# A change to a kernel

A Trainium2 kernel in Tile. Each change is traced through the code before it is run; then its result is given, and at the end why.

## The reference

~~~python
import jax, jax.numpy as jnp
from jax import lax
import numpy as np
D_MODEL = 1024
BATCH = 1
SEQ = 2048
DEPTH = 1
CHUNK = 64
Q_BLOCK = 2 * CHUNK
HEAD_DIM = 64
MIX_WIDTH = D_MODEL
RWKV_WIDTH = MIX_WIDTH // 2
SB_WIDTH = MIX_WIDTH - RWKV_WIDTH
RWKV_HEADS = RWKV_WIDTH // HEAD_DIM
SB_HEADS = SB_WIDTH // HEAD_DIM
DECAY_LORA = 64
AAA_LORA = 64
GATE_LORA = 128
D_FF = 4 * D_MODEL
RMS_EPS = 1e-5
GN_EPS = 64e-5
RWKV_COLS = 3 * RWKV_WIDTH + DECAY_LORA + AAA_LORA + GATE_LORA
SB_COLS = 3 * SB_WIDTH
IN_COLS = RWKV_COLS + SB_COLS
kernel_name = "hybrid_rwkv7_stickbreak_block"
def _rmsnorm(x, g):
    xf = x.astype(jnp.float32)
    y = xf * lax.rsqrt(jnp.mean(xf * xf, axis=-1, keepdims=True) + RMS_EPS)
    return (y * g.astype(jnp.float32)).astype(x.dtype)
def _token_shift(p):
    return jnp.pad(p[:, :-1], ((0, 0), (1, 0), (0, 0)))
def _rwkv7_time_mix(p, mu, w0, w_decay_up, a0, w_aaa_up, w_gate_up, k_k, k_a, r_k, gn_w, gn_b):
    B, T, _ = p.shape
    H, dh = RWKV_HEADS, HEAD_DIM
    p = p + mu * (_token_shift(p) - p)
    W = RWKV_WIDTH
    splits = [W, 2 * W, 3 * W, 3 * W + DECAY_LORA, 3 * W + DECAY_LORA + AAA_LORA]
    r, k, v, xw, xa, xg = jnp.split(p, splits, axis=-1)
    w = -jax.nn.softplus(-(w0 + jnp.tanh(xw) @ w_decay_up)) - 0.5
    a = jax.nn.sigmoid(a0 + xa @ w_aaa_up)
    g = jax.nn.sigmoid(xg) @ w_gate_up
    def heads(t):
        return t.reshape(B, T, H, dh).astype(jnp.float32)
    r, w, k, v, a = heads(r), heads(w), heads(k), heads(v), heads(a)
    kk = k * k_k.reshape(H, dh).astype(jnp.float32)
    kk = kk / jnp.maximum(jnp.sqrt(jnp.sum(kk * kk, axis=-1, keepdims=True)), 1e-12)
    k = k * (1.0 + (a - 1.0) * k_a.reshape(H, dh).astype(jnp.float32))
    decay = jnp.exp(-jnp.exp(w))
    def step(S, inp):
        r_t, d_t, k_t, v_t, a_t, b_t = inp
        sa = jnp.einsum('bhvk,bhk->bhv', S, a_t)
        S = S * d_t[:, :, None, :] + sa[..., None] * b_t[:, :, None, :] + v_t[..., None] * k_t[:, :, None, :]
        return S, jnp.einsum('bhvk,bhk->bhv', S, r_t)
    def seq_first(t):
        return jnp.swapaxes(t, 0, 1)
    S0 = jnp.zeros((B, H, dh, dh), jnp.float32)
    xs = (seq_first(r), seq_first(decay), seq_first(k), seq_first(v), seq_first(-kk), seq_first(kk * a))
    _, y = lax.scan(step, S0, xs)
    y = jnp.swapaxes(y, 0, 1)
    mean = jnp.mean(y, axis=-1, keepdims=True)
    var = jnp.mean(jnp.square(y - mean), axis=-1, keepdims=True)
    y = (y - mean) * lax.rsqrt(var + GN_EPS) * gn_w.reshape(H, dh).astype(jnp.float32) + gn_b.reshape(H, dh).astype(jnp.float32)
    bonus = jnp.sum(r * k * r_k.astype(jnp.float32), axis=-1, keepdims=True) * v
    out = (y + bonus).reshape(B, T, RWKV_WIDTH) * g.astype(jnp.float32)
    return out.astype(p.dtype)
def _stick_breaking_attention(p, sb_gain):
    B, T, _ = p.shape
    H, dh = SB_HEADS, HEAD_DIM
    q, k, v = jnp.split(p, 3, axis=-1)
    def to_heads(t):
        return t.reshape(B, T, H, dh).transpose(0, 2, 1, 3)
    q, k, v = to_heads(q), to_heads(k), to_heads(v)
    scale = HEAD_DIM ** -0.5
    outs = []
    for blk in range(T // Q_BLOCK):
        start = blk * Q_BLOCK
        end = start + Q_BLOCK
        z = jnp.einsum('bhqd,bhkd->bhqk', q[:, :, start:end], k[:, :, :end]).astype(jnp.float32) * scale
        causal = jnp.arange(end)[None, :] < (start + jnp.arange(Q_BLOCK))[:, None]
        log_beta = jax.nn.log_sigmoid(z)
        log_keep = jnp.where(causal, log_beta - z, 0.0)
        log_a = log_beta + lax.cumsum(log_keep, axis=3, reverse=True) - log_keep
        att = jnp.where(causal, jnp.exp(log_a), 0.0)
        outs.append(jnp.einsum('bhqk,bhkd->bhqd', att.astype(v.dtype), v[:, :, :end]))
    o = jnp.concatenate(outs, axis=2).transpose(0, 2, 1, 3).astype(jnp.float32)
    o = o * lax.rsqrt(jnp.mean(o * o, axis=-1, keepdims=True) + RMS_EPS) * sb_gain.reshape(H, dh).astype(jnp.float32)
    return o.reshape(B, T, SB_WIDTH).astype(p.dtype)
def setup_inputs(seed: int = 0) -> dict:
    key = jax.random.key(seed)
    ks = jax.random.split(key, 21)
    n = jax.random.normal
    f32 = jnp.float32
    return {
        "x": n(ks[0], (BATCH, SEQ, D_MODEL), f32),
        "ln1_g": 1.0 + 0.02 * n(ks[1], (DEPTH, D_MODEL), f32),
        "w_in": n(ks[2], (DEPTH, D_MODEL, IN_COLS), f32) * D_MODEL ** -0.5,
        "tok_mu": jax.random.uniform(ks[3], (DEPTH, RWKV_COLS), f32),
        "w0": jax.random.uniform(ks[4], (DEPTH, RWKV_WIDTH), f32, -6.0, -1.0),
        "w_decay_up": n(ks[5], (DEPTH, DECAY_LORA, RWKV_WIDTH), f32) * 0.5 * DECAY_LORA ** -0.5,
        "a0": 0.1 * n(ks[6], (DEPTH, RWKV_WIDTH), f32),
        "w_aaa_up": n(ks[7], (DEPTH, AAA_LORA, RWKV_WIDTH), f32) * 0.5 * AAA_LORA ** -0.5,
        "w_gate_up": n(ks[8], (DEPTH, GATE_LORA, RWKV_WIDTH), f32) * GATE_LORA ** -0.5,
        "k_k": 0.85 + 0.05 * n(ks[9], (DEPTH, RWKV_WIDTH), f32),
        "k_a": 1.0 + 0.05 * n(ks[10], (DEPTH, RWKV_WIDTH), f32),
        "r_k": 0.1 * n(ks[11], (DEPTH, RWKV_HEADS, HEAD_DIM), f32),
        "gn_w": 1.0 + 0.02 * n(ks[12], (DEPTH, RWKV_WIDTH), f32),
        "gn_b": 0.02 * n(ks[13], (DEPTH, RWKV_WIDTH), f32),
        "sb_gain": 1.0 + 0.02 * n(ks[14], (DEPTH, SB_WIDTH), f32),
        "w_out": n(ks[15], (DEPTH, MIX_WIDTH, D_MODEL), f32) * MIX_WIDTH ** -0.5,
        "ln2_g": 1.0 + 0.02 * n(ks[16], (DEPTH, D_MODEL), f32),
        "w_up": n(ks[17], (DEPTH, D_MODEL, D_FF), f32) * D_MODEL ** -0.5,
        "w_down": n(ks[18], (DEPTH, D_FF, D_MODEL), f32) * 0.5 * D_FF ** -0.5,
        "lnf_g": 1.0 + 0.02 * n(ks[19], (D_MODEL,), f32),
    }
def reference(x, ln1_g, w_in, tok_mu, w0, w_decay_up, a0, w_aaa_up, w_gate_up, k_k, k_a, r_k,
              gn_w, gn_b, sb_gain, w_out, ln2_g, w_up, w_down, lnf_g):
    for l in range(DEPTH):
        h = _rmsnorm(x, ln1_g[l])
        p = h @ w_in[l]
        y_rwkv = _rwkv7_time_mix(p[..., :RWKV_COLS], tok_mu[l], w0[l], w_decay_up[l], a0[l],
                                 w_aaa_up[l], w_gate_up[l], k_k[l], k_a[l], r_k[l], gn_w[l], gn_b[l])
        y_sb = _stick_breaking_attention(p[..., RWKV_COLS:], sb_gain[l])
        x = x + jnp.concatenate([y_rwkv, y_sb], axis=-1) @ w_out[l]
        h = _rmsnorm(x, ln2_g[l])
        x = x + jnp.square(jax.nn.relu(h @ w_up[l])) @ w_down[l]
    return _rmsnorm(x, lnf_g)
_first_inputs = setup_inputs
def setup_inputs(seed=0):
    import zlib
    import numpy as np
    out = dict(_first_inputs(seed))
    spreads = {}
    factors = {'ln1_g': 2.93,
     'w_decay_up': 8.0,
     'a0': 4.336,
     'k_k': 3.642,
     'k_a': 3.353,
     'gn_w': 8.0,
     'gn_b': 8.0,
     'sb_gain': 5.301,
     'ln2_g': 5.735,
     'lnf_g': 2.844}
    for name, (base, spread) in spreads.items():
        noise = np.random.default_rng([zlib.crc32(name.encode()), seed]).standard_normal(out[name].shape)
        drawn = base * np.exp(spread * noise) if base else spread * noise
        out[name] = __import__('jax').numpy.asarray(drawn.astype(out[name].dtype))
    for name, factor in factors.items():
        out[name] = (out[name] * factor).astype(out[name].dtype)
    return out
_narrow_inputs = setup_inputs
def setup_inputs(seed=0):
    out = dict(_narrow_inputs(seed))
    wider = {'k_k': 5.69, 'gn_w': 5.6, 'gn_b': 5.51, 'sb_gain': 5.52, 'lnf_g': 3.21}
    for name, times in wider.items():
        mean = out[name].mean()
        out[name] = (mean + times * (out[name] - mean)).astype(out[name].dtype)
    return out
_drawn_inputs = setup_inputs
def setup_inputs(seed=0):
    import zlib
    import numpy as np
    out = dict(_drawn_inputs(seed))
    spreads = {}
    factors = {}
    for name, (base, spread) in spreads.items():
        noise = np.random.default_rng([zlib.crc32(name.encode()), seed]).standard_normal(out[name].shape)
        drawn = base * np.exp(spread * noise) if base else spread * noise
        out[name] = __import__('jax').numpy.asarray(drawn.astype(out[name].dtype))
    for name, factor in factors.items():
        out[name] = (out[name] * factor).astype(out[name].dtype)
    return out
~~~

## The kernel

This version passes the check below. Parts that the changes do not touch are left out, as marked.

~~~python
from contextlib import ExitStack
import numpy as np
import concourse.bass as bass
import concourse.tile as tile
from concourse import mybir
from concourse.masks import make_identity
F32 = mybir.dt.float32
F32R = mybir.dt.float32r
BF16 = mybir.dt.bfloat16
AF = mybir.ActivationFunctionType
ALU = mybir.AluOpType
PS = bass.MemoryType.PSUM
T, D, FF = 2048, 1024, 4096
def split_w(nc,pool,tag,src,shape,name,bufs=2,hi_eng='act',fbufs=None):
    wf=pool.tile(shape,F32,tag=tag+"f",name=name+"f",bufs=fbufs or bufs)
    nc.sync.dma_start(out=wf,in_=src)
    hi=pool.tile(shape,F32R,tag=tag+"h",name=name+"h",bufs=bufs)
    lo=pool.tile(shape,F32R,tag=tag+"l",name=name+"l",bufs=bufs)
    if hi_eng=='act': nc.scalar.copy(hi,wf)
    else: nc.vector.tensor_copy(out=hi,in_=wf)
    nc.gpsimd.tensor_tensor(out=lo,in0=wf,in1=hi.bitcast(F32),op=ALU.subtract)
    return hi,lo
def mm3(nc,ps,lh,ll,rh,rl,first,last):
    nc.tensor.matmul(ps,lhsT=lh,rhs=rh,start=first,stop=False)
    nc.tensor.matmul(ps,lhsT=lh,rhs=rl,start=False,stop=False)
    nc.tensor.matmul(ps,lhsT=ll,rhs=rh,start=False,stop=last)
def rstd_of(nc,pool,ssq,n,eps,consts,name,shape=[128,1],rt=""):
    ms=pool.tile(shape,F32,tag="ms"+rt,name="ms"+name,bufs=4)
    nc.gpsimd.tensor_scalar(ms,ssq,1.0/n,eps,ALU.mult,ALU.add)
    rs=pool.tile(shape,F32,tag="rs"+rt,name="rs"+name,bufs=4)
    nc.gpsimd.tensor_tensor(out=rs,in0=ms,in1=consts['mhalf'][:,0:1].to_broadcast(shape) if shape[1]>1 else consts['mhalf'][:,0:1],op=ALU.pow)
    return rs
def norm_T(nc,pool,psT,xt,gb,hT,tt,consts,name,tag='tr',bufs=1,inplace=False,jtag='junk',jbufs=1,xn=None):
    junk=pool.tile([128,1024],BF16,tag=jtag,name="junk"+name,bufs=jbufs)
    ssq=pool.tile([128,1],F32,tag="ssq",name="ssq"+name,bufs=4)
    nc.scalar.activation(junk,xt,AF.Square,accum_out=ssq)
    rs=rstd_of(nc,pool,ssq,D,1e-5,consts,name,rt='x')
    if inplace: xn=xt
    elif xn is None: xn=pool.tile([128,1024],F32,tag="xn",name="xn"+name,bufs=bufs)
# ... lines 40 to 42 left out
    for g in range(2):
        ps=psT.tile([128,4,128],F32,tag=tag,name=f"tr{name}{g}",bufs=2)
# ... lines 45 to 53 left out
def stage3(tc,consts,x,ys,w_out,g2,w_up,w_down,gf,gnw,gnb,gaincol,out,x2d,VB=1):
    yd,vrd,bond,gd,sbd=ys
    nc=tc.nc; V=nc.vector; P=nc.gpsimd; A=nc.scalar; TE=nc.tensor
    with ExitStack() as ctx:
        rctx=ExitStack()
        rp=rctx.enter_context(tc.tile_pool(name="s3r",bufs=1,reuse_waits="tile",side="right"))
        wol=rp.tile([128,8,1024],F32R,name="wol")
        gnwb=rp.tile([128,512],F32,name="gnw"); gnbb=rp.tile([128,512],F32,name="gnb")
        nc.sync.dma_start(out=gnwb,in_=gnw.to_broadcast([128,512]))
        nc.sync.dma_start(out=gnbb,in_=gnb.to_broadcast([128,512]))
        sp0=ctx.enter_context(tc.tile_pool(name="s3",bufs=1,reuse_waits="tile"))
        pp=ctx.enter_context(tc.tile_pool(name="p3",bufs=1,reuse_waits="tile",space=PS))
        hTs={}; accs={}
        def mixed(gt,sp,rp):
            n=f"{gt}"; rows=slice(128*gt,128*gt+128)
            yt=rp.tile([128,1024],F32,tag="yin",name="y3_"+n,bufs=2)
            vt=rp.tile([128,512],F32,tag="vin",name="v3_"+n,bufs=VB)
            gt_=rp.tile([128,512],F32,tag="gin",name="g3_"+n,bufs=VB)
            bo=rp.tile([128,8],F32,tag="bin",name="b3_"+n,bufs=2)
# ... lines 73 to 76 left out
            m=rp.tile([128,8],F32,tag="gm",name="gm"+n,bufs=2)
# ... lines 78 to 80 left out
            s=rp.tile([128,16],F32,tag="gs",name="gs"+n,bufs=2)
            for k in (1,0):
                sq=rp.tile([128,8,64],F32,tag="gsq",name=f"gsq{n}{k}",bufs=1)
# ... lines 84 to 96 left out
        def prep(half,tt,sp,rp):
            gt=half*8+tt
            yt=mixed(gt,sp,rp)
            xt=rp.tile([128,1024],F32,tag="xin",name=f"x3_{gt}",bufs=2)
            nc.sync.dma_start(out=xt,in_=x[128*gt:128*gt+128])
            yh=sp.tile([128,8,128],F32R,tag="yh",name=f"yh{gt}",bufs=2)
            yl=sp.tile([128,8,128],F32R,tag="yl",name=f"yl{gt}",bufs=2)
            for g in range(2):
                ps=pp.tile([128,4,128],F32,tag="tr",name=f"ytr{gt}{g}",bufs=2)
# ... lines 106 to 110 left out
        def outproj(half,tt,wo,ready):
            gt=half*8+tt; yh,yl,xt=ready
            dst=xt if half else accs[0][tt]
            pss=[pp.tile([128,512],F32,tag="dn",name=f"op{gt}{n}",bufs=3) for n in range(2)]
            for n,kt in [(n,kt) for n in range(2) for kt in range(8)]:
                mm3(nc,pss[n],yh[:,kt],yl[:,kt],wo[0][n][:,kt],wo[1][:,kt,512*n:512*n+512],kt==0,kt==7)
            for n in range(2):
                V.tensor_tensor(out=dst[:,512*n:512*n+512],in0=pss[n],in1=xt[:,512*n:512*n+512],op=ALU.add)
            if half==1: nc.sync.dma_start(out=x2d[128*tt:128*tt+128],in_=dst)
        g2b=sp0.tile([128,1024],F32,name="g2b"); nc.sync.dma_start(out=g2b,in_=g2.to_broadcast([128,1024]))
        def new_h(half,b):
            hTs[half,b]=[sp0.tile([128,8,512],F32R,tag=f"hT{b}{k}",name=f"hT{half}{b}{k}") for k in range(2)]
        def up(half,c,sp):
            gs=[]; ws=[]
            for f in range(2):
                ft=2*c+f
                gs.append([sp.tile([128,1024],F32R,tag=f"g{k}{f}",name=f"g{k}{half}{ft}",bufs=2) for k in "hl"])
                ws.append(split_w(nc,mw,"wu",w_up[ft],[128,8,128],f"wu{half}{ft}"))
            for f,b in ([(0,0),(1,0),(0,1),(1,1)] if c==0 else [(0,0),(0,1),(1,0),(1,1)]):
                wh,wl=ws[f]; gh,gl=gs[f]; n=f"{half}{2*c+f}{b}"; bl=slice(512*b,512*b+512)
                hT=hTs[half,b]
                ps=pp.tile([128,512],F32,tag="up",name="up"+n,bufs=3)
                for kt in range(8):
                    mm3(nc,ps,wh[:,kt],wl[:,kt],hT[0][:,kt],hT[1][:,kt],kt==0,kt==7)
                r=sp.tile([128,512],F32,tag="r",name="r"+n,bufs=2)
                A.activation(r,ps,AF.Relu)
                A.activation(gh[:,bl],r,AF.Square)
                m=sp.tile([128,512],F32,tag="m",name="m"+n,bufs=2)
# ... lines 139 to 141 left out
        def down(half,c,gs,sp,after=None):
            ws=[split_w(nc,sp,"wd",w_down[128*(2*c+f):128*(2*c+f)+128],[128,1024],f"wd{half}{2*c+f}",hi_eng='dve') for f in range(2)]
            for tt in range(8):
                for n in range(2):
                    ps=pp.tile([128,512],F32,tag="dn",name=f"dn{half}{c}{tt}{n}",bufs=3)
                    for f in range(2):
                        gh,gl=gs[f]; wh,wl=ws[f]
                        mm3(nc,ps,gh[:,128*tt:128*tt+128],gl[:,128*tt:128*tt+128],wh[:,512*n:512*n+512],wl[:,512*n:512*n+512],f==0,f==1)
                    a=accs[half][tt][:,512*n:512*n+512]
                    V.tensor_tensor(out=a,in0=a,in1=ps,op=ALU.add)
                if after: after(tt)
        def final(half,tt,sp):
            a=accs[half][tt]
            o=sp.tile([128,1024],F32,tag="xn",name=f"fo{half}{tt}",bufs=2)
            ssq=sp.tile([128,1],F32,tag="ssq",name=f"fssq{half}{tt}",bufs=4)
            A.activation(o,a,AF.Square,accum_out=ssq)
            rs=rstd_of(nc,sp,ssq,D,1e-5,consts,f"f{half}{tt}")
            V.scalar_tensor_tensor(out=o,in0=a,scalar=rs,in1=gfb,op0=ALU.mult,op1=ALU.mult)
            nc.sync.dma_start(out=out[1024*half+128*tt:1024*half+128*tt+128],in_=o)
        accs[0]=[sp0.tile([128,1024],F32,tag=f"acc{i}",name=f"acc0_{i}") for i in range(8)]
        mw=ctx.enter_context(tc.tile_pool(name="s3u",bufs=1,reuse_waits="tile"))
        with tc.tile_pool(name="s3w",bufs=1,reuse_waits="tile") as wp:
            new_h(0,0)
            wo=[[sp0.tile([128,8,512],F32R,tag=f"hT1{n}",name=f"wo{n}") for n in range(2)],None]
            wo[1]=wol
            for n,k in [(n,k) for n in range(2) for k in range(4)]:
                sl=slice(512*n,512*n+512); ks=slice(2*k,2*k+2)
                src=rp.tile([128,2,512],F32,tag="xin",name=f"wor{n}{k}",bufs=2)
# ... lines 170 to 179 left out
            def norm2(tt):
                if tt==4: new_h(0,1)
                norm_T(nc,wp,pp,accs[0][tt],g2b,hTs[0,tt//4],tt%4,consts,f"m0{tt}",xn=rp.tile([128,1024],F32,tag="xin",name=f"xnm0{tt}",bufs=2) if tt>4 else None)
# ... lines 183 to 190 left out
        gfb=ctx.enter_context(tc.tile_pool(name="s3g",bufs=1,reuse_waits="tile",side="right")).tile([128,1024],F32,name="gfb"); nc.sync.dma_start(out=gfb,in_=gf.to_broadcast([128,1024]))
        with tc.tile_pool(name="s3m",bufs=1,reuse_waits="tile") as mp:
            for c in range(16):
                gs=up(0,c,mp)
                if c==15:
                    for b in range(2):
                        new_h(1,b)
                        for tt in range(4):
                            xt=mp.tile([128,1024],F32,tag="xn",name=f"x2r{b}{tt}",bufs=2)
# ... lines 200 to 202 left out
            accs[1]=[sp0.tile([128,1024],F32,tag=f"acc{i}",name=f"acc1_{i}") for i in range(8)]
# ... lines 204 to 207 left out
def mk_consts(tc,cp):
    nc=tc.nc
    c={}
    c['ident']=cp.tile([128,128],F32,name="ident"); make_identity(nc,c['ident'])
    c['mhalf']=cp.tile([128,1],F32,name="mhalf"); nc.gpsimd.memset(c['mhalf'],-0.5)
    return c
def make_hT(nc,pool,pp,x,g1col,hT,b,consts):
    for tt in range(4):
        gt=4*b+tt
        xt=pool.tile([128,1024],F32,tag="xin",name=f"x1_{gt}",bufs=2)
        nc.sync.dma_start(out=xt,in_=x[128*gt:128*gt+128])
        norm_T(nc,pool,pp,xt,g1col,hT,tt,consts,f"i{gt}")
def inproj(nc,sp,pp,w_in,ct,hT,name,hi_eng='act',bufs=1,fb=1):
    wh,wl=split_w(nc,sp,"w",w_in[ct],[128,8,128],f"w{name}",bufs=2,hi_eng=hi_eng,fbufs=fb)
    ps=pp.tile([128,512],F32,tag="mm",name=f"ip{name}",bufs=bufs)
    for kt in range(8):
        mm3(nc,ps,wh[:,kt],wl[:,kt],hT[0][:,kt],hT[1][:,kt],kt==0,kt==7)
    return ps
def stage2(tc,consts,kd,qd,vd,sbd,cfg=None):
# ... lines 227 to 229 left out
    with ExitStack() as ctx:
        sp=ctx.enter_context(tc.tile_pool(name="s2",bufs=1,reuse_waits="tile"))
        pz=ctx.enter_context(tc.tile_pool(name="p2z",bufs=1,reuse_waits="tile",space=PS))
        pp=ctx.enter_context(tc.tile_pool(name="p2",bufs=1,reuse_waits="tile",space=PS,side="right"))
        NS=g['NS']
        ss=[]
        def loadq(h,p):
            Q=sp.tile([128,2,256],F32R,tag="Q",name=f"Q{h}{p}",bufs=g['QB'])
            for i in range(2):
                nc.sync.dma_start(out=Q[64*i:64*i+64].bitcast(F32),in_=qd[h][:,:,256*p:256*p+256].rearrange("k d t -> d k t"))
            return Q
        cnt=[0,0]
        def load(hp):
            r=[]
            for j in range(2):
                h=2*hp+j
                K=sp.tile([128,2048],F32R,tag="K",name=f"K{h}",bufs=3)
                V=sp.tile([128,16,128],F32R,tag="V",name=f"V{h}",bufs=3)
                nc.sync.dma_start(out=K.bitcast(F32),in_=kd[h].rearrange("k d t -> (k d) t"))
                nc.sync.dma_start(out=V.bitcast(F32).rearrange('p t (k d) -> p t k d',k=2),in_=vd[hp][:,:,j])
                r.append((K,V))
            return r
        def attend(h,p,K,V,ots):
            Q=loadq(h,p)
            if not ss:
                for i in range(NS):
                    ss.append(sp.tile([128,1025],F32,name=f"keep{i}"))
# ... lines 257 to 262 left out
            for j in range(npiece-1,-1,-1):
                atts=[]
                for i in range(2):
# ... lines 266 to 268 left out
                    z=pz.tile([128,1024],F32,tag="z",name=f"z{n}{j}{i}",bufs=2)
# ... lines 270 to 278 left out
                    ga=sp.tile([128,1024],F32,tag="ga",name=f"ga{n}{j}{i}",bufs=g['GA'])
                    A.activation(ga[:,o:],z[:,:W],AF.Sigmoid,scale=0.125)
                    E=sp.tile([128,1025],F32,tag="E",name=f"E{n}{j}{i}",bufs=g['E'])
# ... lines 282 to 289 left out
            OT=pp.tile([128,256],F32,tag="OT",name="OT"+n,bufs=1)
            first=True
            for j,atts in allatts:
# ... lines 293 to 297 left out
                for gi,grp in enumerate(groups):
                    tr=pp.tile([128,2,256],F32,tag="tr",name=f"tr{n}{j}{gi}",bufs=3)
# ... lines 300 to 307 left out
                    th=sp.tile([128,2,256],F32R,tag="th",name=f"th{n}{j}{gi}",bufs=g["TH"])
                    tl=sp.tile([128,2,256],F32R,tag="tl",name=f"tl{n}{j}{gi}",bufs=g.get("TL",g["TH"]))
                    cnt[1]+=1
                    if g['hi'][cnt[1]%len(g['hi'])]: V_.tensor_copy(out=th[sl],in_=tr[sl])
                    else: A.copy(th[sl],tr[sl])
                    V_.tensor_tensor(out=tl[sl],in0=tr[sl],in1=th[sl].bitcast(F32),op=ALU.subtract)
                    for k,kt in enumerate(grp):
                        q0=128 if alone else 0
                        end=(kt==0)
                        TE.matmul(OT[:,q0:],lhsT=V[:,kt,:],rhs=th[:,k,q0:],start=first,stop=False,skip_group_check=True)
                        first=False
                        TE.matmul(OT[0:64,q0:],lhsT=V[:,kt,0:64],rhs=tl[:,k,q0:],start=False,stop=end,skip_group_check=True)
            V_.tensor_copy(out=ots[:,h%2],in_=OT)
        def finish(hp,p,ots):
            n=f"{hp}{p}"
            o=pp.tile([128,2,2,64],F32,tag="OT",name="o"+n,bufs=1)
            for i in range(2):
                for j in range(2):
                    TE.matmul(o[:,i,j],lhsT=ots[:,j,128*i:128*i+128],rhs=consts['ii'],start=True,stop=True)
            osb=sp.tile([128,2,128],F32,tag="osb",name="osb"+n,bufs=g["SB"])
            V_.tensor_copy(out=osb,in_=o.rearrange("p i j d -> p i (j d)"))
            nc.sync.dma_start(out=sbd[256*p:256*p+256,128*hp:128*hp+128].rearrange("(i p) d -> p i d",i=2),in_=osb)
        todo=[]
        def step():
            gen,fin=todo.pop(0)
            for _ in gen: pass
            if fin: finish(*fin)
        for hp in range(4):
            kvq=load(hp)
            for p in (range(8) if hp%2 else range(7,-1,-1)):
                ots=sp.tile([128,2,256],F32,tag="ots",name=f"ots{hp}{p}",bufs=g["OB"])
                for j in range(2):
                    gen=attend(2*hp+j,p,*kvq[j],ots)
                    next(gen)
                    todo.append((gen,(hp,p,ots) if j else None))
                    if len(todo)>g['lead']: step()
        while todo: step()
def sb_consts(tc,cp,c):
    nc=tc.nc
    c['identr']=cp.tile([128,128],F32R,name="identr"); nc.vector.tensor_copy(out=c['identr'],in_=c['ident'])
    m=cp.tile([128,128],F32R,name="cmask"); c['cmask']=m
    nc.gpsimd.memset(m.bitcast(F32),0.0)
    nc.gpsimd.affine_select(m,m.bitcast(F32),pattern=[[-1,128]],base=0,channel_multiplier=1,compare_op=ALU.is_gt,fill=-1e30)
    c['ii']=cp.tile([128,64],F32,name="ii"); nc.vector.tensor_tensor(out=c['ii'],in0=c['ident'][:,0:64],in1=c['ident'][:,64:128],op=ALU.add)
def w_in_layout(w): return np.ascontiguousarray(w.reshape(8,128,26,128).transpose(2,1,0,3))
C_DEC=float(np.exp(-0.5))
def rw_consts(tc,cp,c,smalls,wd,wa):
    nc=tc.nc
    sm=cp.tile([128,34],F32,name="smalls"); nc.sync.dma_start(out=sm,in_=smalls[:,0:34])
    c['mu']=sm[:,0:14]
    c['omu']=cp.tile([128,14],F32,name="omu"); nc.vector.tensor_scalar(c['omu'],sm[:,0:14],-1.0,1.0,ALU.mult,ALU.add)
    hv=cp.tile([128,16],F32,name="halves"); nc.vector.tensor_scalar_mul(hv,sm[:,14:30],0.5)
    c['w0h']=hv[:,0:4]; c['a0h']=hv[:,4:8]; c['kkh']=hv[:,8:12]; c['kah']=hv[:,12:16]; c['kk']=sm[:,22:26]
    c['kar']=cp.tile([128,4],F32,name="kar"); nc.vector.tensor_scalar(c['kar'],hv[:,12:16],-1.0,1.0,ALU.mult,ALU.add)
    c['sel']=cp.tile([128,2],F32,name="sel"); nc.vector.memset(c['sel'],0.0)
    nc.vector.memset(c['sel'][0:64,0:1],1.0); nc.vector.memset(c['sel'][64:128,1:2],1.0)
    c['selrk']=cp.tile([128,4,2],F32,name="selrk")
    for pr in range(4): nc.vector.tensor_scalar_mul(c['selrk'][:,pr],c['sel'],sm[:,30+pr:31+pr])
    c['wda']=cp.tile([128,512],F32,name="wda")
    nc.sync.dma_start(out=c['wda'][0:64],in_=wd); nc.sync.dma_start(out=c['wda'][64:128],in_=wa)
    c['smask']=cp.tile([128,256],F32,name="smask"); nc.vector.memset(c['smask'],1.0); nc.vector.memset(c['smask'].rearrange("p (c t) -> p c t",t=64)[:,:,0:1],0.0)
    for e in range(2):
        m=cp.tile([128,2,64],F32,name=f"pm{e}"); nc.gpsimd.memset(m,1.0)
        rc=0 if e==0 else 1
        for rows in range(2):
            for col in range(2):
                op=ALU.is_ge if col==rc else ALU.is_gt
                v=m[64*rows:64*rows+64,col]
                nc.gpsimd.affine_select(v,v,pattern=[[1,64]],base=0,channel_multiplier=-1,compare_op=op,fill=0.0)
        c[f'pm{e}']=m.rearrange('p h t -> p (h t)')
    c['rnb']=[]
    for i in range(3):
        r=cp.tile([128,4,2],F32,name=f"rnb{i}"); nc.vector.memset(r,1.0); c['rnb'].append(r)
    c['last']=cp.tile([128,14],F32,name="last"); nc.vector.memset(c['last'],0.0)
def inproj_h(nc,sp,pp,w_in,ct,hT,name,bufs=2,fb=2,WB=(2,2,2),c_hp=None):
    ps=pp.tile([128,512],F32,tag="mm",name=f"ip{name}",bufs=bufs)
    for hv in range(2):
        wf=sp.tile([128,4,128],F32,tag="wf",name=f"wf{name}{hv}",bufs=WB[0])
        nc.sync.dma_start(out=wf,in_=w_in[ct][:,4*hv:4*hv+4])
        wl=sp.tile([128,4,128],F32R,tag="wl",name=f"wl{name}{hv}",bufs=WB[2])
        wh=sp.tile([128,4,128],F32R,tag="wh",name=f"wh{name}{hv}",bufs=WB[1])
        with (c_hp or ExitStack)():
            nc.scalar.copy(wh,wf)
            nc.gpsimd.tensor_tensor(out=wl,in0=wf,in1=wh.bitcast(F32),op=ALU.subtract)
        for k in range(4):
            kt=4*hv+k
            mm3(nc,ps,wh[:,k],wl[:,k],hT[0][:,kt],hT[1][:,kt],kt==0,kt==7)
    return ps
def sb_proj(nc,sp,pp,w_in,kd,qd,vd,b,hT,c,pairs,inproj,tb=2):
    for pr in pairs:
        n=f"{b}{pr}"
        for ct,dst in ((18,kd),(14,qd)):
            ps=inproj(nc,sp,pp,w_in,ct+pr,hT,f"s{ct}"+n,bufs=tb)
            hi=sp.tile([128,512],F32R,tag="stg",name=f"hi{ct}"+n,bufs=c["SB"]); lo=sp.tile([128,512],F32R,tag="stg",name=f"lo{ct}"+n,bufs=c["SB"])
            with c['hp']():
                nc.scalar.copy(hi,ps)
                nc.vector.tensor_tensor(out=lo,in0=ps,in1=hi.bitcast(F32),op=ALU.subtract)
            for k,t in ((0,hi),(1,lo)):
                nc.sync.dma_start(out=dst[2*pr:2*pr+2,k,:,512*b:512*b+512],in_=t.bitcast(F32))
        ps=inproj(nc,sp,pp,w_in,22+pr,hT,"sv"+n,bufs=tb)
        vt=sp.tile([128,512],F32,tag="stg",name="vt"+n,bufs=c["SB"])
        with c['hp'](): nc.scalar.copy(vt,ps)
        ps=pp.tile([128,4,2,64],F32,tag="mm",name="vT"+n,bufs=tb)
        for tt in range(4):
            nc.tensor.transpose(ps[:,tt],vt[:,128*tt:128*tt+128],c['ident'])
        hi=sp.tile([128,512],F32R,tag="stg",name="vhi"+n,bufs=c["SB"]); lo=sp.tile([128,512],F32R,tag="stg",name="vlo"+n,bufs=c["SB"])
        pf=ps.rearrange("p t j d -> p (t j d)")
        with c['hp']():
            nc.scalar.copy(hi,pf)
            nc.vector.tensor_tensor(out=lo,in0=pf,in1=hi.bitcast(F32),op=ALU.subtract)
        for k,t in ((0,hi),(1,lo)):
            nc.sync.dma_start(out=vd[pr][:,4*b:4*b+4,:,k],in_=t.bitcast(F32).rearrange("p (t j d) -> p t j d",j=2,d=64))
def stage1(tc,c,x,w_in,kd,qd,vd,scr,yd,vrd,bond,gd,wg,g1,NH=8,NC=16,TB=1,WB=(2,2,2),SBP=(0,1,2,3),SB=5,LB=1,HP=800,ORD='0sgh1xy',ASE='a',YB=1):
    nc=tc.nc; V=nc.vector; A=nc.scalar; P=nc.gpsimd; TE=nc.tensor
    with ExitStack() as late:
        early=ExitStack()
        pool=lambda st,name,**k: st.enter_context(tc.tile_pool(name=name,bufs=1,reuse_waits="tile",**k))
# ... lines 425 to 427 left out
        S=c1q.tile([128,4,128],F32,name="S"); V.memset(S,0.0)
        hp=lambda: tc.high_priority(offset=HP) if HP else ExitStack()
        c['hp']=hp; c['SB']=SB
        def t512(tag,name,bufs=1,dt=F32): return sp.tile([128,512],dt,tag=tag,name=name,bufs=bufs)
        def t256(tag,name,bufs=TB): return sp.tile([128,256],F32,tag=tag,name=name,bufs=bufs)
        def shifted(ct,hT,n,tag,bufs,halves=False):
            ps=inproj_h(nc,sp,pp,w_in,ct,hT,n,WB=WB,c_hp=hp)
            with hp():
              pm=sp.tile([128,513],F32,tag="pm",name="pm"+n,bufs=2)
              P.tensor_copy(out=pm[:,0:1],in_=c['last'][:,ct:ct+1])
              A.activation(pm[:,1:513],ps,AF.Copy,scale=c['mu'][:,ct:ct+1])
              P.tensor_copy(out=c['last'][:,ct:ct+1],in_=pm[:,512:513])
              r=[]
              w=256 if halves else 512
              for i in range(512//w):
                o=sp.tile([128,w],F32,tag=tag,name=f"{tag}{n}{i}",bufs=bufs)
                V.scalar_tensor_tensor(out=o,in0=ps[:,w*i:w*i+w],scalar=c['omu'][:,ct:ct+1],in1=pm[:,w*i:w*i+w],op0=ALU.mult,op1=ALU.add)
                r.append(o)
            return r if halves else r[0]
        ucnt=[0]
        def unit(b,hf,pr,rkv,LW,DC):
            n=f"{b}{hf}{pr}"
            rnb=c['rnb'][ucnt[0]%3]; ucnt[0]+=1
            tk=slice(256*hf,256*hf+256)
            rs,ks,vs=(t[hf] for t in rkv)
            u=pp.tile([128,256],F32,tag="t",name="u"+n,bufs=2)
            a=pp.tile([128,256],F32,tag="t",name="a"+n,bufs=2)
            TE.matmul(u,lhsT=c['wda'][0:64,128*pr:128*pr+128],rhs=LW[0:64,tk],start=True,stop=True)
            TE.matmul(a,lhsT=c['wda'][64:128,128*pr:128*pr+128],rhs=LW[64:128,tk],start=True,stop=True)
            sg=t256("sg","sg"+n); A.activation(sg,u,AF.Tanh,scale=0.5,bias=c['w0h'][:,pr:pr+1])
            V.tensor_scalar(sg,sg,0.5,0.5,ALU.mult,ALU.add)
            ta=t256("ta","ta"+n); A.activation(ta,a,AF.Tanh,scale=0.5,bias=c['a0h'][:,pr:pr+1])
            V.tensor_tensor_scan(sg,c['smask'],sg,0.0,ALU.mult,ALU.add)
            Dt=sp.tile([128,4,65],F32,tag="Dt",name="Dt"+n,bufs=TB)
# ... lines 462 to 464 left out
            Di=sg; A.activation(Di,sg,AF.Exp,scale=C_DEC)
            sq=t256("sq","sq"+n,1); A.activation(sq,ks,AF.Square,scale=c['kk'][:,pr:pr+1])
            st=pp.tile([128,4,2],F32,tag="t",name="st"+n,bufs=2)
            for ch in range(4):
                ab=64 if ch%2==0 else 0
                TE.matmul(st[ab:ab+64,ch],lhsT=sq[:,64*ch:64*ch+64],rhs=c['sel'],start=True,stop=True)
            for e in range(2):
                ab=64 if e==0 else 0
                V.tensor_scalar_max(rnb[ab:ab+64,e::2],st[ab:ab+64,e::2],1e-24)
                V.reciprocal(rnb[ab:ab+64,e::2],rnb[ab:ab+64,e::2])
            km=t256("km","km"+n); V.tensor_scalar(km,ta,c['kah'][:,pr:pr+1],c['kar'][:,pr:pr+1],ALU.mult,ALU.add)
            V.tensor_tensor(out=km,in0=km,in1=ks,op=ALU.mult)
            kkh=ks; P.tensor_scalar(kkh,ks,c['kkh'][:,pr:pr+1],1.0,ALU.mult,ALU.mult)
            V.scalar_tensor_tensor(out=ta,in0=ta,scalar=1.0,in1=kkh,op0=ALU.add,op1=ALU.mult)
            AR=cqs[hf].tile([128,2,4,64],F32,tag="AR",name="AR"+n,bufs=NH//2)
            BK=sp.tile([128,2,4,64],F32,tag="BK",name="BK"+n,bufs=2)
            v4=lambda t: t.rearrange("p (c e t) -> p c e t",e=2,t=64)
            D4=Dt.rearrange("p (c e) t -> p c e t",e=2)
            V.tensor_tensor(out=AR[:,:,0:4:3],in0=v4(rs),in1=D4[:,:,:,1:65],op=ALU.mult)
            rk=rs; P.tensor_tensor(out=rk,in0=rs,in1=km,op=ALU.mult)
            V.scalar_tensor_tensor(out=AR[:,:,1:3],in0=v4(kkh),scalar=-2.0,in1=D4[:,:,:,0:64],op0=ALU.mult,op1=ALU.mult)
            V.tensor_tensor(out=BK[:,:,0:4:3],in0=v4(km),in1=v4(Di),op=ALU.mult)
            P.tensor_tensor(out=BK[:,:,1:3],in0=v4(ta),in1=v4(Di),op=ALU.mult)
            return rs,vs,rk,AR,BK,rnb
        def unit2(b,hf,pr,first,UV,DC,bon):
            n=f"{b}{hf}{pr}"
            rs,vs,rk,AR,BK,rnb=first
            vt=pp.tile([128,2,128],F32,tag="t",name="vt"+n,bufs=2)
            for i in range(2):
                TE.transpose(vt[:,i],vs[:,128*i:128*i+128],c['ident'])
            for cc in range(2):
                for e in range(2):
                    A.copy(UV[cc][64*e:64*e+64,e,2*pr:2*pr+2],vt[64*e:64*e+64,cc])
            bt=pp.tile([128,2,2],F32,tag="t",name="bt"+n,bufs=2)
            for i in range(2):
                TE.matmul(bt[:,i],lhsT=rk[:,128*i:128*i+128],rhs=c['selrk'][:,pr],start=True,stop=True)
            A.copy(bon[:,:,2*pr:2*pr+2],bt)
            P1=[cqs[hf].tile([128,2,2,128],F32,tag="P1",name=f"P1{n}{cc}",bufs=NC//2) for cc in range(2)]
            p1=[pp.tile([128,4,128],F32,tag="t",name=f"p1{n}{j}",bufs=2) for j in range(2)]
            for ch in range(4):
                for j in range(2):
                    TE.matmul(p1[j][:,ch],lhsT=BK[64*j:64*j+64,ch//2,2*(ch%2):2*(ch%2)+2],rhs=AR[64*j:64*j+64,ch//2,2*(ch%2):2*(ch%2)+2],start=True,stop=True)
            for ch in range(4):
                for j in range(2):
                    V.scalar_tensor_tensor(out=P1[ch//2][:,ch%2,j],in0=p1[j][:,ch],scalar=rnb[:,ch,j:j+1],in1=c[f'pm{ch%2}'],op0=ALU.mult,op1=ALU.mult)
            AS=sp.tile([128,2,2,32],F32,tag="AS",name="AS"+n,bufs=1)
            for cc in range(2):
                for e in range(2):
                    ab=64 if e==0 else 0
                    for q in range(2):
                        o=ab+32*q
                        (P.tensor_copy if ASE=='p' else A.copy)(out=AS[o:o+32,cc],in_=P1[cc][o:o+32,e,:,o:o+32])
            nc.sync.dma_start(out=scr['A'][b][hf][pr].rearrange("c p t -> p c t"),in_=AS.rearrange("p c j t -> p (c j) t"))
            bsv=BK.rearrange("p c (e h) t -> p (c e) (h t)",e=2); BS=BK.rearrange("p c (e h) t -> p (c e) h t",e=2)
            P.tensor_tensor(out=bsv,in0=bsv,in1=DC[:,:,pr:pr+1].to_broadcast([128,4,128]),op=ALU.mult)
            bk=pp.tile([128,4,128],F32,tag="t",name="bk"+n,bufs=2)
            for ch in range(4):
                TE.transpose(bk[:,ch],BS[:,ch],c['ident'])
            BT=[cqs[hf].tile([128,2,2,64],F32,tag="BT",name=f"BT{n}{cc}",bufs=NC//2) for cc in range(2)]
            for cc in range(2):
                V.tensor_tensor(out=BT[cc].rearrange("p c j d -> p (c j) d"),in0=bk[:,2*cc:2*cc+2].rearrange("p c (j d) -> p (c j) d",j=2),in1=rnb[:,2*cc:2*cc+2].rearrange("p c j -> p (c j)").unsqueeze(2).to_broadcast([128,4,64]),op=ALU.mult)
            return AR,BT,P1
        def solve(b,hf):
            n=f"{b}{hf}"
            Am=cqs[0].tile([128,32,32],F32,tag="Am",name="Am"+n,bufs=1)
            for k in range(2):
                nc.sync.dma_start(out=Am[64*k:64*k+64],in_=scr['A'][b][hf].rearrange("r c (b i) t -> (r c b) i t",i=32))
            X=cqs[0].tile([128,16,32],F32,tag="Xs",name="Xs"+n,bufs=1)
            P.memset(X,0.0)
            xf=X.rearrange("p j t -> p (j t)")
            for k in range(2): P.memset(xf[64*k:64*k+64,16*k:512:33],1.0)
            tm=cqs[0].tile([128,16,32],F32,tag="tm",name="tm"+n,bufs=1)
# ... lines 537 to 540 left out
            for k in range(2):
                nc.sync.dma_start(out=scr['X'][b][hf].rearrange("r c (b j) t -> (r c b) j t",j=32)[:,16*k:16*k+16],in_=X[64*k:64*k+64])
            XT=c1q.tile([128,4,4,32],F32,tag="XT",name="XT"+n,bufs=2)
            nc.sync.dma_start(out=XT.rearrange("p r c t -> p (r c) t"),in_=scr['X'][b][hf].rearrange("r c p t -> p (r c) t"))
            return XT
        def chain(b,hf,units,UV,XT,DC,bon):
            for ch in range(4):
                n=f"{b}{hf}{ch}"; e=ch%2; cc=ch//2
                ab=64 if e==0 else 0; vb=64-ab
                cr=vb; ca=ab
                if e==0:
                    W=pc.tile([128,8,64],F32,tag="ws",name="W"+n,bufs=1)
                    for h in range(8):
                        for e2 in range(2):
                            a2=64-64*e2; v2=64-a2
                            TE.matmul(W[a2:a2+64,h],lhsT=units[h//2][2][cc][v2:v2+64,e2,h%2,a2:a2+64],rhs=UV[cc][v2:v2+64,e2,h],start=True,stop=True)
                    Ws=c1q.tile([128,8,64],F32,tag="Ws",name="Ws"+n,bufs=1)
                    A.copy(Ws,W)
                X=pc.tile([128,4,2,64],F32,tag="X",name="Xp"+n,bufs=2)
                for r in range(4):
                    TE.matmul(X[:,r],lhsT=units[r][0][:,cc,2*e:2*e+2],rhs=S[:,r],start=r==0,stop=False,skip_group_check=True)
                SD=c1q.tile([128,4,64],F32,tag="SD",name="SD"+n,bufs=1)
                for j in range(2):
                    P.tensor_tensor(out=SD[64*j:64*j+64],in0=S[64*j:64*j+64,:,64*j:64*j+64],in1=DC[64*j:64*j+64,ch].unsqueeze(2).to_broadcast([64,4,64]),op=ALU.mult)
                R=c1q.tile([128,8,64],F32,tag="R",name="R"+n,bufs=1)
                X=X.rearrange("p r j d -> p (r j) d")
                Up=pc.tile([128,8,64],F32,tag="U",name="Up"+n,bufs=1)
                for q in range(2):
                    o=ab+32*q
                    if q:
                        for h in range(8):
                            P1=units[h//2][2]
                            TE.matmul(X[o:o+32,h],lhsT=P1[cc][ab:ab+32,e,h%2,ca+32:ca+64],rhs=UV[cc][ab:ab+32,e,h],start=False,stop=False,skip_group_check=True)
                    V.tensor_tensor(out=R[o:o+32],in0=X[o:o+32],in1=Ws[o:o+32],op=ALU.add)
                    for h in range(8):
                        TE.matmul(Up[o:o+32,h],lhsT=XT[o:o+32,h//2,2*cc+h%2],rhs=R[o:o+32,h],start=True,stop=True,skip_group_check=True)
                    A.copy(UV[cc][o:o+32,e],Up[o:o+32])
                Sp=pc.tile([128,4,64],F32,tag="ws",name="Sp"+n,bufs=1)
                for h in range(8):
                    j=h%2; BT=units[h//2][1]
                    TE.matmul(Sp[64*j:64*j+64,h//2],lhsT=BT[cc][:,e,j],rhs=UV[cc][:,e,h],start=h<2,stop=True,skip_group_check=True)
                for j in range(2):
                    V.tensor_tensor(out=S[64*j:64*j+64,:,64*j:64*j+64],in0=SD[64*j:64*j+64],in1=Sp[64*j:64*j+64],op=ALU.add)
                for h in range(8):
                    P1=units[h//2][2]
                    TE.matmul(X[vb:vb+64,h],lhsT=P1[cc][:,e,h%2,cr:cr+64],rhs=UV[cc][:,e,h],start=False,stop=h==7,skip_group_check=True)
                if e==0: ysb=c1q.tile([128,8,64],F32,tag="ysb",name="ysb"+n,bufs=YB)
                A.copy(ysb[vb:vb+64],X[vb:vb+64])
                if e:
                    t0=512*b+256*hf+128*cc
                    nc.sync.dma_start(out=yd[t0:t0+128],in_=ysb.rearrange("p h d -> p (h d)"))
                    for k in range(2):
                        nc.sync.dma_start(out=vrd[t0+64*k:t0+64*k+64],in_=UV[cc][64*k:64*k+64,k].rearrange("p h d -> p (h d)"))
                    nc.sync.dma_start(out=bond[t0:t0+128],in_=bon[:,cc])
        g1b=sp.tile([128,1024],F32,name="g1b"); nc.sync.dma_start(out=g1b,in_=g1.to_broadcast([128,1024]))
        def make_h(b):
            hT=[sp.tile([128,8,512],F32R,tag=f"hT{k}",name=f"hT{b}{k}",bufs=1) for k in range(2)]
            for tt in range(4):
                gt=4*b+tt; tk=slice(128*tt,128*tt+128); xs=[]
                ssq=sp.tile([128,2],F32,tag="ssq",name=f"ssq{gt}",bufs=4)
                for g in range(2):
                    xt=t512("stg",f"x1_{gt}{g}",SB); xs.append(xt)
                    nc.sync.dma_start(out=xt,in_=x[128*gt:128*gt+128,512*g:512*g+512])
                    with hp():
                        junk=sp.tile([128,512],BF16,tag="junk",name=f"junk{gt}{g}",bufs=1)
                        A.activation(junk,xt,AF.Square,accum_out=ssq[:,g:g+1])
                with hp():
                    rs=sp.tile([128,1],F32,tag="rsx",name=f"rs{gt}",bufs=4)
                    P.tensor_tensor(out=rs,in0=ssq[:,0:1],in1=ssq[:,1:2],op=ALU.add)
                    P.tensor_scalar(rs,rs,1.0/D,1e-5,ALU.mult,ALU.add)
                    P.tensor_tensor(out=rs,in0=rs,in1=c['mhalf'],op=ALU.pow)
                    for g in range(2):
                        V.scalar_tensor_tensor(out=xs[g],in0=xs[g],scalar=rs,in1=g1b[:,512*g:512*g+512],op0=ALU.mult,op1=ALU.mult)
                        ps=pp.tile([128,4,128],F32,tag="mm",name=f"tri{gt}{g}",bufs=2)
                        for j in range(4): TE.transpose(ps[:,j],xs[g][:,128*j:128*j+128],c['ident'])
                        hi=hT[0][:,4*g:4*g+4,tk]
                        A.copy(hi,ps)
                        V.tensor_tensor(out=hT[1][:,4*g:4*g+4,tk],in0=ps,in1=hi.bitcast(F32),op=ALU.subtract)
            return hT
        def lora(b,hT):
            LW=shifted(12,hT,f"w{b}","LW",LB)
            A.activation(LW[0:64],LW[0:64],AF.Tanh)
            return LW
        def pair(b,hT,pr):
            return (shifted(pr,hT,f"r{b}{pr}","rr",8,True),shifted(4+pr,hT,f"k{b}{pr}","kk",8,True),shifted(8+pr,hT,f"v{b}{pr}","vv",8,True))
        def gate(b,hT):
            GT=shifted(13,hT,f"g{b}","stg",SB)
            A.activation(GT,GT,AF.Tanh,scale=0.5)
            P.tensor_scalar(GT,GT,0.5,0.5,ALU.mult,ALU.add)
            wgs=t512("stg",f"wg{b}",SB); nc.sync.dma_start(out=wgs,in_=wg)
            for tt in range(4):
                g=pp.tile([128,512],F32,tag="mm",name=f"g{b}{tt}",bufs=2)
                TE.matmul(g,lhsT=GT[:,128*tt:128*tt+128],rhs=wgs,start=True,stop=True)
                gs=t512("stg",f"gs{b}{tt}",SB)
                A.copy(gs,g)
                nc.sync.dma_start(out=gd[512*b+128*tt:512*b+128*tt+128],in_=gs)
        sbp=lambda b,hT: sb_proj(nc,sp,pp,w_in,kd,qd,vd,b,hT,c,SBP,lambda *a,**k: inproj_h(*a,WB=WB,c_hp=hp,**k))
        sbpp=lambda b,hT,pr: sb_proj(nc,sp,pp,w_in,kd,qd,vd,b,hT,c,pr,lambda *a,**k: inproj_h(*a,WB=WB,c_hp=hp,**k))
        def half(b,hf,LW,rkv,hT=None):
            DC=c1q.tile([128,4,4],F32,tag="DC",name=f"DC{b}{hf}",bufs=2)
            bon=c1q.tile([128,2,8],F32,tag="bon",name=f"bon{b}{hf}",bufs=2)
            UV=[cqs[hf].tile([128,2,8,64],F32,tag="UV",name=f"UV{b}{hf}{cc}",bufs=2) for cc in range(2)]
            fs=[]; us=[]
            for pr in range(5):
                if pr<4:
                    if hf==0: rkv.append(pair(b,hT,pr))
                    fs.append(unit(b,hf,pr,rkv[pr],LW,DC))
                if pr>0: us.append(unit2(b,hf,pr-1,fs[pr-1],UV,DC,bon))
            XT=solve(b,hf)
            return lambda: chain(b,hf,us,UV,XT,DC,bon)
        nh=make_h(0)
        for b in range(4):
            hT=nh
            LW=lora(b,hT); rkv=[]; st={}
            def do(k):
                if k=='0': st['c0']=half(b,0,LW,rkv,hT)
                elif k=='1': st['c1']=half(b,1,LW,rkv)
                elif k=='g': gate(b,hT)
                elif k=='s': sbp(b,hT)
                elif k in 'abcd': sbpp(b,hT,('abcd'.index(k),))
                elif k=='h': st['h']=make_h(b+1) if b<3 else None
                elif k=='x': st['c0']()
                elif k=='y':
                    if b==3: early.close()
                    st['c1']()
            for k in ORD: do(k)
            nh=st['h']
def hybrid_block(tc, x, smalls, w_in, wd, wa, wg, g1, g2, gnw, gnb, w_out, w_up, w_down, gf, out):
    nc = tc.nc
    with ExitStack() as ctx:
        cp = ctx.enter_context(tc.tile_pool(name="c", bufs=1))
        dp = ctx.enter_context(tc.tile_pool(name="dr", bufs=1, space=bass.MemoryType.DRAM))
        c = mk_consts(tc, cp)
        dram = lambda name, shape: dp.tile(shape, F32, name=name)
        kd, qd = dram("kd", [8, 2, 64, T]), dram("qd", [8, 2, 64, T])
        vd = [dram(f"vd{h}", [128, 16, 2, 2, 64]) for h in range(4)]
        scr = {k: [[dram(f"scr{k}{b}{h}", [4, 4, 128, 32]) for h in range(2)] for b in range(4)] for k in "AX"}
        yd, vrd, gd, sbd = (dram(n, [T, 512]) for n in ("yd", "vrd", "gd", "sbd"))
        bond = dram("bond", [T, 8])
        x2d = dram("x2d", [T // 2, D])
        sb_consts(tc, cp, c)
        c["gain"] = cp.tile([128, 4], F32, name="gain")
        nc.sync.dma_start(out=c["gain"], in_=smalls[:, 34:38])
        with tc.tile_pool(name="c1", bufs=1, reuse_waits="tile") as c1:
            rw_consts(tc, c1, c, smalls, wd, wa)
            stage1(tc, c, x, w_in, kd, qd, vd, scr, yd, vrd, bond, gd, wg, g1)
        stage2(tc, c, kd, qd, vd, sbd)
        stage3(tc, c, x, (yd, vrd, bond, gd, sbd), w_out, g2, w_up, w_down, gf, gnw, gnb, c["gain"], out, x2d)
def columns(a):
    return np.asarray(a).reshape(-1, 128).T
def by_column_tile(w):
    k, n = w.shape
    return np.ascontiguousarray(w.reshape(k // 128, 128, n // 128, 128).transpose(2, 1, 0, 3))
def kernel(**inputs):
    import concourse.bacc as bacc
    from concourse.bass_utils import run_bass_kernel_spmd
    i = {k: np.asarray(v) for k, v in inputs.items()}
    arrays = {
        "x": i["x"][0],
        "smalls": np.concatenate([columns(i[k]) for k in ("tok_mu", "w0", "a0", "k_k", "k_a", "r_k", "sb_gain")], axis=1),
        "w_in": by_column_tile(i["w_in"][0]),
        "wd": i["w_decay_up"][0],
        "wa": i["w_aaa_up"][0],
        "wg": i["w_gate_up"][0],
        "gnw": i["gn_w"],
        "gnb": i["gn_b"],
        "w_out": i["w_out"][0],
        "w_up": by_column_tile(i["w_up"][0]),
        "w_down": i["w_down"][0],
        "g1": i["ln1_g"],
        "g2": i["ln2_g"],
        "gf": i["lnf_g"].reshape(1, -1),
# ... lines 713 to 715 left out
    args = {k: nc.dram_tensor(k, a.shape, mybir.dt.from_np(a.dtype), kind="ExternalInput").ap() for k, a in arrays.items()}
    args["out"] = nc.dram_tensor("out", (T, D), F32, kind="ExternalOutput").ap()
    with tile.TileContext(nc, schedule_with_timeline_sim=True) as tc:
        hybrid_block(tc, **args)
    r = run_bass_kernel_spmd(nc, [arrays], core_ids=[0])
    return r.results[0]["out"].reshape(1, T, D)
~~~

## The check

Each version is built for the chip and then run in the instruction-level simulator with its race detector on. The run must end, and the outputs must be finite and agree with the reference within bounds. A version can fail by a data race, a semaphore race, a deadlock, NaN or inf, wrong values, a read of memory that it has not written, or a refusal by the build. The simulator fills memory that was never written with NaN and refuses most reads of bytes that still belong to an earlier tile. Tile gives a tile its slot at its first write; tiles of one tag take their slots in the order in which the code first writes them, while other ready work may be reordered; a deadlock over slots is found when the kernel is built. The race detector takes semaphore waits and drains, with what follows from them, as order. Queue order serves between TensorE's matmuls and transposes, except in the row-tile case below; on another engine it does not order a compute instruction's write after an earlier compute instruction's read, whatever the distance. It also counts as data races, when nothing orders them, two engines on one PSUM bank and 32-partition quadrant, reads included; two matmuls from different row tiles of one tiling mode into one bank and quadrant; and two Pool instructions in which different Q7 cores both read or both write the same 16 partitions, the cores being counted from each operand's start partition. A wait on an engine's compute instruction covers its earlier compute instructions. Most reads of SBUF or PSUM bytes last written under another tensor's name are refused, padding included.

## Change 1, to the kernel above

~~~diff
--- before.py
+++ after.py
@@ -417,7 +417,7 @@
             nc.vector.tensor_tensor(out=lo,in0=pf,in1=hi.bitcast(F32),op=ALU.subtract)
         for k,t in ((0,hi),(1,lo)):
             nc.sync.dma_start(out=vd[pr][:,4*b:4*b+4,:,k],in_=t.bitcast(F32).rearrange("p (t j d) -> p t j d",j=2,d=64))
-def stage1(tc,c,x,w_in,kd,qd,vd,scr,yd,vrd,bond,gd,wg,g1,NH=8,NC=16,TB=1,WB=(2,2,2),SBP=(0,1,2,3),SB=5,LB=1,HP=800,ORD='0sgh1xy',ASE='a',YB=1):
+def stage1(tc,c,x,w_in,kd,qd,vd,scr,yd,vrd,bond,gd,wg,g1,NH=8,NC=16,TB=1,WB=(2,2,2),SBP=(0,1,2,3),SB=5,LB=1,HP=800,ORD='0sgh1yx',ASE='a',YB=1):
     nc=tc.nc; V=nc.vector; A=nc.scalar; P=nc.gpsimd; TE=nc.tensor
     with ExitStack() as late:
         early=ExitStack()
~~~

### Trace

1. The diff has one hunk: the default `ORD` of `stage1` goes from `'0sgh1xy'` to `'0sgh1yx'`. No tile, tag, shape, `bufs` count or operand changes. What moves is the call `st['c1']()` (with `early.close()` at `b==3`) ahead of `st['c0']()`. This touches much of what `chain` uses, among it `S`, `UV`, `XT`, `DC`, `bon`, `ysb`, the PSUM tags `ws`, `X` and `U`, and the DRAM tensors `yd`, `vrd` and `bond`.

2. Does any caller override the default? `hybrid_block` calls `stage1(tc, c, x, w_in, ... wg, g1)`, which ends at `g1`, so the new string is live. `for k in ORD: do(k)` runs 0, s, g, h, 1, y, x for each of b = 0..3. Both closures exist before y, since `'0'` sets `st['c0']` and `'1'` sets `st['c1']`. There is no missing key.

3. Do slots run out or close a cycle? `XT`, `DC` and `bon` have two buffers, one per half, and both halves were already prepared before either chain ran. `AR` has NH//2 = 4 buffers per `cqs[hf]` for four pairs. `P1` and `BT` have NC//2 = 8 for 4 x 2 tiles, and `UV` has 2 for cc = 0, 1. The next first write in these tags comes from `half(b+1,0)`, after both chains of b in code order. `solve` writes `XT` for b+1 after that too. The printed tags show no cycle.

4. Do the one-buffer tags inside `chain` still rotate? For ch = 0, `W` takes `ws`, `Ws` copies it, then `Sp` takes `ws`. For ch = 1 there is no `W`. `ysb` is made at e = 0, filled in rows vb = 0..63, then at e = 1 in rows 64..127, then stored. Each chain call completes two such rounds, and neither call leaves an open `ysb` to the other. Swapping whole calls leaves this sequence intact.

5. Do the DRAM stores collide? `t0=512*b+256*hf+128*cc` gives 256 and 384 for b = 0, hf = 1, then 0 and 128 for hf = 0. The ranges are disjoint and every row is still written, so later stages find no unwritten row from this cause.

6. What carries between the two calls? `S` is one tile, zeroed once by `V.memset(S,0.0)`. In each ch, `X[:,r]` is formed with `rhs=S[:,r]`, `SD` is `S` times `DC[...,ch]`, and the last step writes `S[...] = SD + Sp`. The reference scan is `S = S * d_t + ...`, in token order. The question is whether each chunk reads the state left by the chunk before it.

7. First trip: b = 0, hf = 1 reads the all-zero `S` for tokens 256..319. The reference state there holds 256 tokens of updates. The call ends with `S` holding only tokens 256..511. Then hf = 0 computes tokens 0..63 from that `S`, where the reference has zero. Tokens 0..255 now depend on later tokens.

8. Middle trip: b = 1 runs 768..1023, then 512..767. Last trip: b = 3 runs 1792..2047, then 1536..1791. Every block of 512 is inverted. No other line rebuilds `S`; `units`, `DC` and `XT` are local to a half.

9. Could decay hide the error? The reference has w = -softplus(-(w0+...)) - 0.5, with w0 between -6 and -1. At w0 = -6 with a small LoRA term, exp(w) is near 0.0015, so 256 steps keep about e^-0.38, near 0.7. Such channels hold the state across a half. `yd` then feeds the group norm, which rescales it, and the `w_out` product. Early rows such as token 0 should be v_0 times a dot product, but gain a read of a full foreign state. The error is gross and finite: it is the same recurrence from another bounded state.

10. Is the swap a race? Tile tracks `S` from the new code order, so writes and reads of `S` are ordered by that order. Nothing printed leaves an access unordered.

11. What of `early.close()` at b = 3? It now precedes `st['c0']()`. That chain reads `units` tiles and `UV` from `cqs[0]`. Whether `cqs[0]` belongs to `early` is in lines 425 to 427, which are left out. If it does, tiles are used after their pool closes, and a refusal or a bad read could come first. The page facts do not say what the builder does then, so this stays an open risk.

12. Weighing: the inverted recurrence over `S` is certain on every schedule and already hits b = 0. The closed-pool use concerns b = 3 only and rests on unseen lines. The forecast is a finite output that differs from the reference, with a build refusal as the main alternative.

Verdict before the run: it gives wrong values (chance of passing: 1 in 100).

### Result

The version gave wrong values.

~~~text
output 0 (1, 2048, 1024): relative error 1.462e-01 (under 2e-2 is asked for); farthest at (0, 0, 635): -6.296062469482422 for 4.715982913970947
~~~

## Why change 1 failed

Another version passed the same check. Against the failing version:

~~~diff
--- before.py
+++ after.py
@@ -417,7 +417,7 @@
             nc.vector.tensor_tensor(out=lo,in0=pf,in1=hi.bitcast(F32),op=ALU.subtract)
         for k,t in ((0,hi),(1,lo)):
             nc.sync.dma_start(out=vd[pr][:,4*b:4*b+4,:,k],in_=t.bitcast(F32).rearrange("p (t j d) -> p t j d",j=2,d=64))
-def stage1(tc,c,x,w_in,kd,qd,vd,scr,yd,vrd,bond,gd,wg,g1,NH=8,NC=16,TB=1,WB=(2,2,2),SBP=(0,1,2,3),SB=5,LB=1,HP=800,ORD='0sgh1yx',ASE='a',YB=1):
+def stage1(tc,c,x,w_in,kd,qd,vd,scr,yd,vrd,bond,gd,wg,g1,NH=8,NC=16,TB=1,WB=(2,2,2),SBP=(0,1,2,3),SB=5,LB=1,HP=800,ORD="01gsxhy",HH=800,ASE='a',YB=1):
     nc=tc.nc; V=nc.vector; A=nc.scalar; P=nc.gpsimd; TE=nc.tensor
     with ExitStack() as late:
         early=ExitStack()
@@ -449,7 +449,7 @@
             n=f"{b}{hf}{pr}"
             rnb=c['rnb'][ucnt[0]%3]; ucnt[0]+=1
             tk=slice(256*hf,256*hf+256)
-            rs,ks,vs=(t[hf] for t in rkv)
+            rs,ks,vs=(t[:,tk] for t in rkv)
             u=pp.tile([128,256],F32,tag="t",name="u"+n,bufs=2)
             a=pp.tile([128,256],F32,tag="t",name="a"+n,bufs=2)
             TE.matmul(u,lhsT=c['wda'][0:64,128*pr:128*pr+128],rhs=LW[0:64,tk],start=True,stop=True)
@@ -599,12 +599,12 @@
                 gt=4*b+tt; tk=slice(128*tt,128*tt+128); xs=[]
                 ssq=sp.tile([128,2],F32,tag="ssq",name=f"ssq{gt}",bufs=4)
                 for g in range(2):
-                    xt=t512("stg",f"x1_{gt}{g}",SB); xs.append(xt)
+                    xt=t512("rr" if tt<2 else "kk",f"x1_{gt}{g}",4); xs.append(xt)
                     nc.sync.dma_start(out=xt,in_=x[128*gt:128*gt+128,512*g:512*g+512])
-                    with hp():
+                    with tc.high_priority(offset=HH):
                         junk=sp.tile([128,512],BF16,tag="junk",name=f"junk{gt}{g}",bufs=1)
                         A.activation(junk,xt,AF.Square,accum_out=ssq[:,g:g+1])
-                with hp():
+                with tc.high_priority(offset=HH):
                     rs=sp.tile([128,1],F32,tag="rsx",name=f"rs{gt}",bufs=4)
                     P.tensor_tensor(out=rs,in0=ssq[:,0:1],in1=ssq[:,1:2],op=ALU.add)
                     P.tensor_scalar(rs,rs,1.0/D,1e-5,ALU.mult,ALU.add)
@@ -622,7 +622,7 @@
             A.activation(LW[0:64],LW[0:64],AF.Tanh)
             return LW
         def pair(b,hT,pr):
-            return (shifted(pr,hT,f"r{b}{pr}","rr",8,True),shifted(4+pr,hT,f"k{b}{pr}","kk",8,True),shifted(8+pr,hT,f"v{b}{pr}","vv",8,True))
+            return (shifted(pr,hT,f"r{b}{pr}","rr",4),shifted(4+pr,hT,f"k{b}{pr}","kk",4),shifted(8+pr,hT,f"v{b}{pr}","vv",4))
         def gate(b,hT):
             GT=shifted(13,hT,f"g{b}","stg",SB)
             A.activation(GT,GT,AF.Tanh,scale=0.5)
~~~

The swapped default `ORD='0sgh1yx'` makes `do` run `st['c1']()` before `st['c0']()`. Both closures call `chain`, which carries one recurrent tile `S`, zeroed once by `V.memset(S,0.0)`. Each chunk reads it with `rhs=S[:,r]` and then writes `out=S[64*j:64*j+64,:,64*j:64*j+64],in0=SD[...],in1=Sp[...]`. The reference `step` applies this update in token order.

For b = 0 the half with tokens 256..511 therefore starts from zero, without 256 tokens of state. Tokens 0..255 then start from the state of 256..511, where the reference has zero. Every later block of 512 is inverted too. The message fits: its farthest element is in row 0, whose RWKV state should be empty before its update, with relative error 1.462e-01 against a bound of 2e-2. No run isolates the intermediate `S`.

In the repair, the first hunk's `ORD="01gsxhy"` puts x before y again, which cures the fault; the string `'0sgh1xy'` protected the earlier passing kernel in the same way.

The deciding rule comes from the code and the reference: `S` must pass through halves in token order. Semaphores honour the written order, so a chip would compute the same wrong recurrence.

The trace in hindsight. Steps 6 and 7 decided it: one `S` carried between calls, and b = 0 entering tokens 0..255 with the state of 256..511. Recounted, the token ranges of steps 5, 7 and 8, the buffer counts of step 3 and the decay estimate of step 9 hold. Step 3's account of which call next writes each half's tiles leans on how `cqs` is built, which is left out. Step 11 rested on left-out lines as well; the result shows that neither a build refusal nor a refused read came first. It does not show which pool `early` holds. The passing version runs x before y, so `early.close()` again follows the last `st['c0']()` and that doubt is absent there.

To carry over. When a change permutes calls by an order string, look for state that one call leaves for the next, such as a tile zeroed once and updated in place, and run the first block by hand against the reference's order. Disjoint output rows and correct tracking of dependencies do not protect a recurrence.
